# A change to a kernel

A Trainium2 kernel in Tile. Each change is traced through the code before it is run; then its result is given, and at the end why.

## The inputs

From the reference program:

~~~python
D_MODEL = 1024
BATCH = 1
SEQ = 512
DEPTH = 2
GRID_W = 64
CTX_LEN = 256
HEAD_DIM = 64
GROUP_WIDTH = D_MODEL // 4
MIX_WIDTH = 4 * GROUP_WIDTH
S5_WIDTH = GROUP_WIDTH
S5_CH = 16
S5_GROUPS = S5_WIDTH // S5_CH
S5_STATE = 64
NA_HEADS = GROUP_WIDTH // HEAD_DIM
NA_KR = 8
NA_KC = 16
GQA_Q_HEADS = GROUP_WIDTH // HEAD_DIM
GQA_KV_HEADS = max(GQA_Q_HEADS // 2, 1)
GQA_GROUP = GQA_Q_HEADS // GQA_KV_HEADS
GQA_BLOCK = 128
LRU_WIDTH = GROUP_WIDTH
LRU_BLOCKS = GROUP_WIDTH // HEAD_DIM
LRU_BLOCK_DIM = LRU_WIDTH // LRU_BLOCKS
LRU_CONV = 4
LRU_C = 8.0
D_FF = ((8 * D_MODEL // 3 + 127) // 128) * 128
FFN_RES = 0.5
ROPE_BASE = 10000.0
EPS = 1e-6
N_MOD = 9
IN_SPLITS = (S5_WIDTH,
             NA_HEADS * HEAD_DIM, NA_HEADS * HEAD_DIM, NA_HEADS * HEAD_DIM,
             GQA_Q_HEADS * HEAD_DIM, GQA_KV_HEADS * HEAD_DIM, GQA_KV_HEADS * HEAD_DIM,
             LRU_WIDTH, LRU_WIDTH)
IN_COLS = sum(IN_SPLITS)
~~~

The reference program's inputs, by name, type and shape:

~~~text
x: float32 [1, 512, 1024]
c: float32 [1, 1024]
ctx: float32 [1, 256, 1024]
c_ctx: float32 [1024]
w_ada: float32 [2, 1024, 9216]
b_ada: float32 [2, 9216]
g_ffn1: float32 [2, 1024]
w_ffn1_in: float32 [2, 1024, 5632]
w_ffn1_out: float32 [2, 2816, 1024]
g_mix: float32 [2, 1024]
w_in: float32 [2, 1024, 2048]
w_out: float32 [2, 1024, 1024]
s5_lambda_re: float32 [2, 2, 16, 64]
s5_lambda_im: float32 [2, 2, 16, 64]
s5_log_step: float32 [2, 2, 16]
s5_b_re: float32 [2, 2, 16, 64, 16]
s5_b_im: float32 [2, 2, 16, 64, 16]
s5_c_re: float32 [2, 2, 16, 16, 64]
s5_c_im: float32 [2, 2, 16, 16, 64]
s5_d: float32 [2, 256]
s5_w_glu: float32 [2, 256, 256]
na_rpb: float32 [2, 4, 15, 31]
gqa_q_norm: float32 [2, 64]
gqa_k_norm: float32 [2, 64]
lru_conv_w: float32 [2, 4, 256]
lru_conv_b: float32 [2, 256]
lru_w_a: float32 [2, 2, 4, 64, 64]
lru_b_a: float32 [2, 2, 256]
lru_w_x: float32 [2, 2, 4, 64, 64]
lru_b_x: float32 [2, 2, 256]
lru_lambda: float32 [2, 2, 256]
g_ffn2: float32 [2, 1024]
w_ffn2_in: float32 [2, 1024, 5632]
w_ffn2_out: float32 [2, 2816, 1024]
g_final: float32 [1024]
~~~

## The kernel

This version passes the check below. Parts that the changes do not touch are left out, as marked.

~~~python
import math
from contextlib import ExitStack, contextmanager
import numpy as np
import concourse.bass as bass
import concourse.tile as tile
from concourse import mybir
from concourse._compat import with_exitstack
F32 = mybir.dt.float32
F32R = mybir.dt.float32r
AF = mybir.ActivationFunctionType
ALU = mybir.AluOpType
P = 128
D = 1024
NT = D // P
TL = 512
TC = 256
TT = TL + TC
DFF = 2816
NFF = DFF // P
# ... lines 20 to 33 stand in the diff
    def __init__(self, ctx, tc, A, out):
        self.tc, self.nc, self.A, self.out = tc, tc.nc, A, out
        self.ctx = ctx
        ent = ctx.enter_context
        self.const = ent(tc.tile_pool(name="const", bufs=1))
        self.small = ent(tc.tile_pool(name="small", bufs=4))
        self.wraw = ent(tc.tile_pool(name="wraw", bufs=5))
        self.wb = ent(tc.tile_pool(name="wb", bufs=4))
        self.psb = ent(tc.tile_pool(name="psb", bufs=2, space=bass.MemoryType.PSUM))
        self.psm = ent(tc.tile_pool(name="psm", bufs=2, space=bass.MemoryType.PSUM))
        self.dram = ent(tc.tile_pool(name="dram", bufs=1, space=bass.MemoryType.DRAM))
        self.pool = ent(tc.tile_pool(name="p", bufs=1))
        self.uid = 0
        self.held = {}
        self.zs = self.xs = None
        self.room(Z_SLOTS, 0)
    def t(self, tag, dt=F32):
        if tag == "z" and self.zs is None:
            tag = "l"
        if tag in SLOTS:
            return self.pool.tile([P, W], dt, name=self.nm(tag), tag=tag, bufs=SLOTS[tag])
        return {"z": self.zs, "x": self.xs}[tag].tile([P, W], dt, name=self.nm(tag), tag=tag)
    def room(self, z, x):
        for name, n in (("xs", x), ("zs", z)):
            held = self.held.pop(name, None)
            if held:
                held.__exit__(None, None, None)
            setattr(self, name, None)
        for name, n in (("xs", x), ("zs", z)):
            if n:
                self.held[name] = self.tc.tile_pool(name=self.nm(name), bufs=n, reuse_waits="tile")
                setattr(self, name, self.held[name].__enter__())
    def bank(self, name, tag="psm"):
        return self.psm.tile([P, 512], F32, name=self.nm(name), tag=tag)
    def nm(self, s):
        self.uid += 1
        return f"{s}_{self.uid}"
    def setup(self):
        nc, c = self.nc, self.const
        self.ident = c.tile([P, P], F32, name="ident")
        nc.gpsimd.dma_start(self.ident, self.A["k_ident"])
        self.ones = c.tile([P, 1], F32, name="ones")
# ... lines 76 to 78 left out
        self.R = c.tile([P, TT], F32, name="R")
# ... lines 80 to 93 left out
        raws = [[], []]
# ... lines 95 to 106 left out
    def setup_rest(self):
# ... lines 108 to 117 left out
        for t, s in ((self.perm, "k_perm"), (self.bones, "k_bones")):
            nc.sync.dma_start(t, self.A[s])
    def load_rpb(self):
# ... lines 121 to 123 left out
        z = self.const.tile([1, 64], F32, name="zrow")
# ... lines 125 to 127 left out
        nc.sync.dma_start(self.rpb[64:64 + m].unsqueeze(0), self.A["na_rpb"].rearrange("l h a b -> (l h a b)").unsqueeze(0))
# ... lines 129 to 131 left out
    def load_vectors(self, l, names=None):
        nc, A = self.nc, self.A
        pk = self.small.tile([P, TT], F32, name=self.nm("pack"), tag="sq", bufs=2)[:, :P]
        if l < 2:
            q = nc.scalar if l == 0 and names == self.FIRST else nc.sync
            r0 = n = 0 if names == self.FIRST else self.row0[self.ROWS[2][0]]
            for name, r in names:
                src = A[name][l]
# ... lines 140 to 143 left out
            if names == self.REST:
                for i, name in enumerate(("gqa_q_norm", "gqa_k_norm")):
                    for hh in range(2):
                        q.dma_start(pk[n - r0 + i:n - r0 + i + 1, hh * 64:hh * 64 + 64], A[name][l][None, :])
                n += 2
        else:
            r0, n = 0, 24
            nc.scalar.dma_start(pk[0:8, :], A["c"][0].rearrange("(a p) -> a p", p=P))
            nc.scalar.dma_start(pk[8:16, :], A["c_ctx"].rearrange("(a p) -> a p", p=P))
            nc.scalar.dma_start(pk[16:24, :], A["g_final"].rearrange("(a p) -> a p", p=P))
        ps = self.bank("pv", "pst")
# ... lines 155 to 163 stand in the diff
    def load_rows(self, t, b):
        raw = self.t("g")
        src = self.A["x"][0, t * P:(t + 1) * P, :] if t < 4 else self.A["ctx"][0, (t - 4) * P:(t - 3) * P, :]
        self.nc.sync.dma_start(raw[:, :512], src[:, b * 512:(b + 1) * 512])
        return raw
    def transpose_rows(self, raws):
        nc = self.nc
        self.h = []
        for j in range(NT):
            ps = self.psb.tile([P, 1024], F32, name=self.nm("px"), tag="psb")
            for t in range(6):
                o = (j % 4) * P
                nc.tensor.transpose(ps[:, t * P:(t + 1) * P], raws[j // 4][t][:, o:o + P], self.ident)
            h = self.t("e")
            (nc.vector.tensor_copy if j % 2 else nc.scalar.copy)(h[:, :TT], ps[:, :TT])
            self.h.append(h)
            self.sq_tile(j, TT, nc.vector)
    def park(self):
        self.hd = self.dram.tile([NT, P, TT], F32, name=self.nm("hd"))
        for j in range(NT):
# ... lines 184 to 187 left out
    def ada_first(self, q0, groups, tags):
        nc = self.nc
        st, kg = {}, groups // 2
        def rows(k0, part=None):
            src = self.A["w_ada"][0, :, q0 * 512:q0 * 512 + 1024].rearrange("(k p) c -> p k c", p=P)
            for k in range(k0, k0 + 2) if part != 1 else ():
                for q in range(2):
                    st[k, q] = self.t(tags[2 * k + q])[:, :512]
                    nc.sync.dma_start(st[k, q], src[:, k, q * 512:(q + 1) * 512])
            if part == 0:
                return
            if k0 == 0:
                st["ps"] = self.bank("pa")
            ps = st["ps"]
            for k in range(k0, k0 + 2):
                for q in range(2):
                    o = 32 * (q * kg + k % kg)
                    nc.tensor.matmul(ps[o:o + 2, :], lhsT=self.s2[:, k, :], rhs=st[k, q], start=(k < kg), stop=(k >= NT - kg))
            if k0 + 2 == NT:
                done()
        def done():
            ps, arow = st["ps"], self.t("z")[:, :512]
            nc.vector.memset(arow, 0.0)
            for q in range(groups):
                nc.scalar.copy(arow[32 * q:32 * q + 2, :], ps[32 * q:32 * q + 2, :])
            pt = self.bank("pt", "pst")
            for b in range(4):
                nc.tensor.transpose(pt[:, b * P:(b + 1) * P], arow[:, b * P:(b + 1) * P], self.ident)
            src = pt.rearrange("p (b q g r) -> p g q b r", b=4, g=kg, q=4 // kg)[:, :, :2, :, 0:2]
            self.ada_add(0, 4 * q0, [src[:, g] for g in range(kg)])
        return [lambda part=None, k=k: rows(k, part) for k in range(0, NT, 2)]
    def ada_add(self, l, c, parts):
        n = parts[0].shape[1] * parts[0].shape[2]
        out = self.mods[l][:, c:c + n, :].rearrange("p (q b) r -> p q b r", b=parts[0].shape[2])
        bias = self.col(l, "b_ada", c, n).rearrange("p (q b) -> p q b", b=parts[0].shape[2]).unsqueeze(3).to_broadcast(list(out.shape))
        for i, x in enumerate(parts):
# ... lines 224 to 254 stand in the diff
        g = self.col(l, gname, 0, 8).unsqueeze(2).to_broadcast([P, NT, 2])
        self.nc.vector.scalar_tensor_tensor(gs, self.mods[l][:, 8 * mi:8 * mi + 8, :], 1.0, g, ALU.add, ALU.mult)
        return gs
    def gate(self, l, mi, f):
        gt = self.small.tile([P, NT, 2], F32, name=self.nm("gt"), tag="gt", bufs=2)
        self.nc.vector.tensor_scalar_mul(gt, self.mods[l][:, 8 * mi:8 * mi + 8, :], f)
        return gt
    def segs(self, nt):
        return ((0, TL, 0),) if nt == TL else ((0, TL, 0), (TL, TT, 1))
    def hg_shift(self, j, l, mi):
        h, lo = self.hg[j]
        sh = self.mods[l][:, 8 * mi + j, :]
        self.nc.scalar.copy(h[:, 0:2], sh)
        self.nc.vector.tensor_sub(lo[:, 0:2], sh, h[:, 0:2].bitcast(F32))
    def hg_tile(self, j, l, mi, gs, nt):
        nc = self.nc
        if j == 0:
            self.hg, self.sx = [], None
        h, lo = self.t("g", F32R), self.t("g", F32R)
        self.hg.append((h, lo))
        if mi is not None:
            self.hg_shift(j, l, mi)
        for a, b, i in self.segs(nt):
            nc.scalar.activation(h[:, 2 + a:2 + b], self.h[j][:, a:b], AF.Copy, scale=gs[:, j, i:i + 1])
            nc.vector.scalar_tensor_tensor(lo[:, 2 + a:2 + b], self.h[j][:, a:b], gs[:, j, i:i + 1],
                                           h[:, 2 + a:2 + b].bitcast(F32), ALU.mult, ALU.subtract)
        if mi is not None:
            self.sq_tile(j, nt)
    def sq_tile(self, j, nt, eng=None):
# ... lines 284 to 286 left out
        else:
            sq = self.small.tile([P, TT], F32, name=self.nm("sq"), tag="sq", bufs=2)
            nc.scalar.square(sq[:, :nt], self.h[j][:, :nt])
            (eng or nc.gpsimd).tensor_add(self.ssq[:, :nt], self.ssq[:, :nt], sq[:, :nt])
    def exp_small(self, pool, out, x):
        V, sh = self.nc.vector, list(out.shape)
        k, r, p = (pool.tile(sh, F32, name=self.nm(t), tag=t + str(sh[1]), bufs=1) for t in ("ex_k", "ex_r", "ex_p"))
        i = pool.tile(sh, mybir.dt.int32, name=self.nm("ex_i"), tag="ex_i" + str(sh[1]), bufs=1)
        V.tensor_scalar(r, x, -104.0, 89.0, ALU.max, ALU.min)
        V.tensor_scalar(k, r, LOG2E, ROUND, ALU.mult, ALU.add)
        V.tensor_scalar_add(k, k, -ROUND)
        V.tensor_scalar_max(k, k, -127.0)
        for c in (LN2_1, LN2_2):
            V.scalar_tensor_tensor(r, k, -c, r, ALU.mult, ALU.add)
        V.tensor_scalar(p, r, 1.0 / 5040, 1.0 / 720, ALU.mult, ALU.add)
# ... lines 302 to 304 left out
        V.tensor_scalar(i, k, 127.0, 8388608.0, ALU.add, ALU.mult)
        V.tensor_mul(out, p, i.bitcast(F32))
    def rsqrt(self, r, src, scale):
        V, sh = self.nc.vector, list(r.shape)
        v, t = (self.small.tile([P, int(np.prod(sh[1:]))], F32, name=self.nm(x), tag=x + str(len(sh)), bufs=2) for x in ("rs_v", "rs_t"))
# ... lines 310 to 312 left out
        V.tensor_scalar(v, src, scale, EPS, ALU.mult, ALU.add)
        V.tensor_scalar(t.bitcast(I32), v.bitcast(I32), 1, None, ALU.logical_shift_right)
        V.tensor_scalar(r.bitcast(I32), t.bitcast(I32), -1.0, 1597463007.0, ALU.mult, ALU.add)
        for _ in range(3):
            V.scalar_tensor_tensor(t, r, -0.5, r, ALU.mult, ALU.mult)
            V.tensor_mul(t, t, v)
            V.scalar_tensor_tensor(r, t, 1.5, r, ALU.add, ALU.mult)
    def rms_factor(self, nt):
        nc = self.nc
        n = nt // P
        ps = self.bank("pr", "pst")
        for i in range(n):
            nc.tensor.matmul(ps[:, i:i + 1], lhsT=self.ssq[:, i * P:(i + 1) * P], rhs=self.ones, start=True, stop=True)
        r = self.small.tile([P, 8], F32, name=self.nm("r6"), tag="r6")
        self.rsqrt(r[:, :n], ps[:, :n], 1.0 / D)
        for b in range(0, n, 4):
            m = min(4, n - b)
            pb = self.bank("pb", "pst")
            for i in range(m):
# ... lines 332 to 362 stand in the diff
        for k in range(kn):
            xh, xl = xs(k)
            for i, (wt, xt) in enumerate(((hi, xl), (lo, xh), (hi, xh))):
                for dst, (a, b) in chunks:
                    nc.tensor.matmul(dst, lhsT=wt[k], rhs=xt[:, a:b], start=(k == 0 and i == 0),
                                     stop=(k == kn - 1 and i == 2))
    def hgx(self, k):
        return self.hg[k]
# ... lines 371 to 375 left out
    def in_tile(self, w, nt):
        ps = self.psb.tile([P, 1024], F32, name=self.nm("pi"), tag="psb")
        self.mm(self.in_chunks(ps, nt), w, self.hgx, NT)
        return ps
    def in_chunks(self, ps, nt):
        o, m = self.at(nt), nt // 2 + 2
        return (ps[:, o - 2:512], (0, m)), (ps[:, 512:o + nt], (m, nt + 2))
    def in_pair(self, wa, wb, nt, late):
        ps = [self.psb.tile([P, 1024], F32, name=self.nm("pi"), tag="psb") for _ in range(2)]
        for i in (1, 0):
            for p, w in zip(ps, (wa, wb)):
                self.mm(self.in_chunks(p, nt)[i:i + 1], w, self.hgx, NT)
# ... lines 388 to 420 stand in the diff
            tb = self.t("z")
            nc.vector.tensor_copy(bc, pa[:, t0 - 2:t0])
            nc.vector.tensor_mul(ta[:, :nt], pa[:, t0:t0 + nt], self.R[:, :nt])
            for a, b, i in self.segs(nt):
                nc.scalar.activation(ta[:, a:b], ta[:, a:b], AF.Silu, bias=bc[:, i:i + 1])
            for a, b, p in parts:
                nc.vector.tensor_mul(tb[:, a:b], p, self.R[:, a:b])
            for a, b, i in self.segs(nt):
                nc.vector.scalar_tensor_tensor(tb[:, a:b], tb[:, a:b], pb[:, t0 - 2 + i:t0 - 1 + i], ta[:, a:b], ALU.add, ALU.mult)
# ... lines 430 to 436 stand in the diff
                if f == f0 + fn - 1:
# ... lines 438 to 444 stand in the diff
                self.last_group(w_out, f0, fn, raw, u, gate)
                continue
            for j in range(NT):
                if j and j % 2 == 0:
                    raw = self.wload(w_out, f0, fn, j * P)
                w = self.wsplit(raw, fn, (j % 2) * P)
                ps = self.psb.tile([P, 1024], F32, name=self.nm("po"), tag="psb")
                self.mm(self.halves(ps, nt) if nt > TL else ((ps[:, :nt], (0, nt)),), w, lambda k: u[f0 + k], fn)
                self.residual(j, ps, gate, nt)
                if last:
                    finish(j)
            f0 += fn
        for hs in hooks:
            for hk in hs:
                hk()
    def u_parts(self, tb, nt):
        uh = self.t("l", F32R)
        ul = self.t("l", F32R)
        self.nc.scalar.copy(uh[:, :nt], tb)
        self.nc.gpsimd.tensor_sub(ul[:, :nt], tb, uh[:, :nt].bitcast(F32))
        return uh, ul
    LO = W // 2
    def st_tile(self, kk, l, mi, gs, nt):
        nc = self.nc
        if kk == 0:
            self.sx = []
        m, w = nt // 2, nt // 2 + 2
        X = [self.t(self.xtag.pop(0), F32R) for _ in range(7)]
        hi = [x[:, :w] for x in X]
        lo = [x[:, self.LO:self.LO + w] for x in X]
        b11, b12, b21, b22 = (x[:, o:o + w] for x in (self.t("l"), self.t("l" if kk == 3 else "e")) for o in (0, self.LO))
        for j, d0, d1 in ((2 * kk, b11, b12), (2 * kk + 1, b21, b22)):
            nc.gpsimd.tensor_copy(d0[:, 0:2], self.mods[l][:, 8 * mi + j, :])
            nc.gpsimd.memset(d1[:, m:w], 0.0)
            for a, b, i in self.segs(nt):
                for dst, c0, c1 in ((d0[:, 2:w], 0, m), (d1, m, nt)):
                    p, q = max(a, c0), min(b, c1)
                    if p < q:
                        nc.scalar.activation(dst[:, p - c0:q - c0], self.h[j][:, p:q], AF.Copy, scale=gs[:, j, i:i + 1])
        def two(i, x):
            nc.scalar.copy(hi[i], x)
            nc.vector.tensor_sub(lo[i], x, hi[i].bitcast(F32))
        E = nc.vector if kk == 3 else nc.gpsimd
        two(0, b11)
        two(1, b21)
        E.tensor_sub(b11, b12, b11)
        E.tensor_sub(b12, b22, b12)
        two(5, b22)
        E.tensor_sub(b22, b22, b11)
        two(2, b22)
        two(3, b11)
        two(4, b12)
# ... lines 497 to 537 stand in the diff
        V.tensor_add(c11, product(1, w), c21)
        V.tensor_add(c21, product(2, w), c21)
        V.tensor_add(c12, product(3, m), c21[:, :m])
        p = product(4, w)
# ... lines 542 to 554 stand in the diff
    def residual(self, j, ps, gate, nt):
        o = self.at(nt) if nt > TL else 0
        for a, b, i in self.segs(nt):
            self.nc.vector.scalar_tensor_tensor(self.h[j][:, a:b], ps[:, o + a:o + b], gate[:, j, i:i + 1], self.h[j][:, a:b],
                                                ALU.mult, ALU.add)
    def last_group(self, w_out, f0, fn, raw, u, gate):
        self.tok = [[self.t("g")[:, :512] for _ in range(2)] for _ in range(4)]
        ws = []
        H = TL // 2
        for j in range(NT):
            if j and j % 2 == 0:
                raw = self.wload(w_out, f0, fn, j * P)
            ws.append(self.split_kept(raw, fn, j))
        for hf in range(2):
            c = slice(hf * H, hf * H + H)
            for j in range(NT):
                ps = self.bank("po")[:, :H] if j % 2 else self.psb.tile([P, 1024], F32, name=self.nm("po"), tag="psb")[:, :H]
                self.mm(((ps, (c.start, c.stop)),), ws[j], lambda k: u[f0 + k], fn)
                h = self.h[j][:, c]
                self.nc.vector.scalar_tensor_tensor(h, ps, gate[:, j, 0:1], h, ALU.mult, ALU.add)
                self.final_tile(j, hf, c)
                if hf and j == SUMS_AT:
                    self.sums(0, slice(0, H))
                if hf and j == FINAL_AT:
                    self.final(0)
        self.final(1)
# ... lines 581 to 593 stand in the diff
        sq = self.ssq[:, c]
        if j:
            sq = self.small.tile([P, TT], F32, name=self.nm("sq"), tag="sq", bufs=2)[:, c]
        nc.scalar.square(sq, self.h[j][:, c])
        if j and not (end and hf):
            nc.gpsimd.tensor_add(self.ssq[:, c], self.ssq[:, c], sq)
        self.sq = sq
        hs, g = self.t("z")[:, c], self.cols[2][:, 16 + j:17 + j]
        end = end and hf
        if end:
# ... lines 604 to 606 left out
        if end:
            self.sums(hf, c)
        ps = self.bank("pf", "pst")
        for i in range(2):
            nc.tensor.transpose(ps[:, i * P:(i + 1) * P], hs[:, i * P:(i + 1) * P], self.ident)
        for i in range(2):
            (nc.scalar.copy if i or end or not hf else nc.vector.tensor_copy)(self.tok[2 * hf + i][j // 4][:, j % 4 * P:j % 4 * P + P],
                                                                    ps[:, i * P:(i + 1) * P])
    def sums(self, hf, c):
        nc = self.nc
        ps = self.bank("pr", "psm")
        for i in range(2):
            for k, t in enumerate((self.ssq[:, c], self.sq)[:hf + 1]):
                nc.tensor.matmul(ps[:, i:i + 1], lhsT=t[:, i * P:(i + 1) * P], rhs=self.ones, start=(k == 0), stop=(k == hf))
        self.r = self.small.tile([P, 8], F32, name=self.nm("r6"), tag="r6")
# ... lines 622 to 632 left out
LOG2PI = 1.0 / (2.0 * math.pi)
PI_1 = 6.28125
PI_2 = 0.0019340515136718750
PI_3 = 2.0 * math.pi - PI_1 - PI_2
NC5 = 95
AHEAD = 2000
# ... lines 639 to 644 left out
class Mixer:
    def __init__(self, net, l, need_ctx):
        self.n, self.l, self.need_ctx = net, l, need_ctx
        self.nc, self.tc, self.A = net.nc, net.tc, net.A
        self.ntq = TT if need_ctx else TL
        self.Y = [None] * NT
        self.out = {}
        self.parts = {}
    def t(self, tag, dt=F32, w=TT):
        return self.n.t(tag, dt)[:, :w]
    def psb(self, name):
        return self.n.psb.tile([P, 1024], F32, name=self.n.nm(name), tag="psb")
    def small_t(self, w, tag, bufs=6):
        return self.n.small.tile([P, w], F32, name=self.n.nm(tag), tag=tag, bufs=bufs)
    def unit_t(self, tag, bufs=3):
        return self.X.tile([P, TT], F32, name=self.n.nm(tag), tag=tag, bufs=bufs)
    def run(self, w_in, w_out, gate, finish):
        n, nt = self.n, self.ntq
        self.w_in = w_in
# ... lines 664 to 682 stand in the diff
            self.held.__exit__(None, None, None)
        if name:
            self.held = self.tc.tile_pool(name=self.n.nm(name), bufs=1, reuse_waits="tile")
            self.X = self.held.__enter__()
    TILES = ((0, 1, "e", 0), (1, 1, "e", 0), (12, 1, "e", 0), (13, 1, "e", 0), (8, 0, "e", 0), (9, 0, "e", 0),
             (10, 1, "e", 0), (11, 1, "e", 0), (14, 0, "e", 0), (15, 0, "e", 0), (2, 0, "l", -1), (3, 0, "l", -1),
             (4, 1, "l", 1), (5, 1, "l", 1), (6, 1, "l", 1), (7, 1, "l", 1))
    def beside(self):
        self.scratch("x5")
        lru, s5 = self.lru(), self.s5()
        self.units = self.attention()
        step = lambda g, k=1: lambda: [next(g) for _ in range(k)]
        side = {1: [self.s5_in], 2: [step(lru), step(s5)], 3: [step(s5), step(lru)], 4: [step(s5), step(lru, 2)],
                5: [step(s5), step(lru)], 6: [step(s5), step(lru, 2)], 7: [step(s5), step(lru), self.gqa_norm],
                8: [step(s5), self.gqa_scale], 9: [step(s5), self.gqa_turn], 10: [step(s5), self.lru_gate],
                11: [lambda: self.scratch("pp"), step(self.units, FIRST_UNITS)]}
        for i in range(12, 15):
            side[i] = [step(self.units, UNITS[self.l])]
        return side
    def evac(self, ps, nt, tag, way):
        n, nc = self.n, self.nc
        with self.tc.high_priority(offset=AHEAD):
            bc = n.small.tile([P, 2], F32, name=n.nm("bc"), tag="bc")
# ... lines 706 to 708 left out
            if way:
                rows = lambda v: v[:, :TL].rearrange("p (r c) -> p r c", r=8)
                nc.vector.tensor_mul(by_columns(out[:, :TL], way), rows(ps[:, o:o + TL]), rows(n.R))
                if nt > TL:
                    nc.vector.tensor_mul(out[:, TL:nt], ps[:, o + TL:o + nt], n.R[:, TL:nt])
            else:
                nc.vector.tensor_mul(out[:, :nt], ps[:, o:o + nt], n.R[:, :nt])
# ... lines 716 to 718 left out
    def split(self, src, nt, tag="l", slow=False):
        nc = self.nc
        hi, lo = self.t("l", F32R), self.t(tag, F32R)
# ... lines 722 to 727 left out
    def lru(self):
        n, nc, l, A = self.n, self.nc, self.l, self.A
        col = n.col
        wl = []
        for gi, w in enumerate((A["lru_w_a"], A["lru_w_x"])):
# ... lines 733 to 743 left out
        for gi, bn in enumerate(("lru_b_a", "lru_b_x")):
            nc.vector.tensor_scalar_mul(hb[:, 4 * gi:4 * gi + 4], col(l, bn, 0, 4), 0.5)
        self.hl = []
        for ct in range(2):
# ... lines 748 to 755 left out
            st = []
# ... lines 757 to 777 left out
            for dr, (r, i, a, s) in enumerate(st):
                nc.gpsimd.tensor_mul(i, i, r)
                z = (lambda v: v) if dr == 0 else rev
                last = s[:, TT - 1:TT] if dr == 0 else s[:, TL:TL + 1]
# ... lines 782 to 790 left out
        nc, nt = self.nc, self.ntq
# ... lines 792 to 817 left out
        self.nc.tensor.matmul(dst, lhsT=q, rhs=kl[:, a:b], start=True, stop=False)
        self.nc.tensor.matmul(dst, lhsT=q, rhs=kh[:, a:b], start=False, stop=True)
    def softmax(self, p, s, acc, bias=None, r=-1.0):
# ... lines 821 to 824 left out
        nc.vector.tensor_tensor_reduce(p, s, bias, r, 3.0e38, ALU.add, ALU.min, accum_out=mx)
# ... lines 826 to 828 left out
        ps = n.bank("pt", "pst")
# ... lines 830 to 834 left out
        todo, at = [], {}
# ... lines 836 to 853 left out
    def group(self, units, done):
        st = {}
        out = []
        m = len(units)
        for u, (score, blocks, vs) in enumerate(units):
            def first(u=u, score=score):
# ... lines 860 to 862 left out
            def second(u=u, blocks=blocks):
                p = st[u]
                pt = self.unit_t("PT", 4)
# ... lines 866 to 888 left out
        ps = n.bank("py", "pst")
# ... lines 890 to 894 left out
    def ctx_units(self, qs, ks, vs, y, r=lambda qi, hh: -1.0):
# ... lines 896 to 900 left out
                ps = self.psb("pc")
# ... lines 902 to 907 left out
    def gqa_norm(self):
# ... lines 909 to 915 left out
        for i, (src, m) in enumerate(zip(self.gts, self.nts)):
            sq = self.t("l")
# ... lines 918 to 925 left out
        for src, m in zip(self.gts[:2], self.nts):
# ... lines 927 to 934 left out
    def gqa_scale(self):
        n, nc = self.n, self.nc
        src = self.gts[2]
        for a, b, _ in n.segs(TT):
            pb = n.bank("pb", "pst")
# ... lines 940 to 947 left out
        for src in self.gts:
# ... lines 949 to 954 left out
    def stack_q(self, src, nt, scale=1.0, tag="g"):
# ... lines 956 to 964 left out
    def stack_k(self, src, hh, tag="g"):
# ... lines 966 to 984 left out
        n, nc, nt = self.n, self.nc, self.ntq
# ... lines 986 to 998 left out
                ps = self.psb("ps")
# ... lines 1000 to 1012 left out
    def na_gather(self, head):
        nc, d = self.nc, self.n.rpb
        g = self.t("e")
        rows = g[:, :384].rearrange("(c r) x -> r c x", r=8)
# ... lines 1017 to 1020 left out
    def na_bias(self, gs, v):
        G = self.nc.gpsimd
# ... lines 1023 to 1030 left out
        n, nc, nt = self.n, self.nc, self.ntq
# ... lines 1032 to 1056 left out
                ps = self.psb("ps")[:, :512]
# ... lines 1058 to 1085 left out
    def s5(self):
        n, nc, co, X = self.n, self.nc, self.n.s5c[self.l], self.X
        V, G = nc.vector, nc.gpsimd
# ... lines 1089 to 1092 left out
        def first(pr):
# ... lines 1094 to 1146 left out
        for pr in range(9):
            cur = first(pr) if pr < 8 else None
            if prev:
                with self.tc.high_priority(offset=-LAG):
                    second(*prev)
            prev = cur
            yield
        yield
    def s5_glu(self):
        n, nc, l, nt = self.n, self.nc, self.l, self.ntq
        nch = nt // 8
        ys, parts = [], []
        for i in range(2):
# ... lines 1160 to 1164 left out
            parts.append(self.split(z, nt))
            ys.append(z)
        raw = n.wload(self.A["s5_w_glu"][l], 0, 2, 0)
        for m in range(2):
            ps = self.psb("pg")
            n.mm(tuple((ps[:, a:b], (a, b)) for a, b, _ in n.segs(nt)), n.wsplit(raw, 2, m * P), lambda k: parts[k], 2)
            sg = self.t("l")
            nc.scalar.activation(sg[:, :nt], ps[:, :nt], AF.Tanh, scale=0.5)
            nc.gpsimd.tensor_scalar(sg[:, :nt], sg[:, :nt], 0.5, 0.5, ALU.mult, ALU.add)
            nc.gpsimd.tensor_mul(ys[m][:, :nt], ys[m][:, :nt], sg[:, :nt])
            self.Y[m] = ys[m]
    ORDER = (6, 7, 0, 1, 4, 5, 2, 3)
    def part(self, k):
        self.parts[k] = self.split(self.Y[k], self.ntq, "l" if k in (4, 5, 2) else "e" if k == 3 else "g", k in self.ORDER[:4])
    def out_proj(self, w_out, gate, finish):
        n, nt = self.n, self.ntq
# ... lines 1181 to 1189 stand in the diff
                xh, xl = self.parts[k]
                for i, (wt, xt) in enumerate(((hi, xl), (lo, xh), (hi, xh))):
                    for dst, (a, b) in ch:
                        self.nc.tensor.matmul(dst, lhsT=wt[k], rhs=xt[:, a:b], start=(c == 0 and i == 0),
                                              stop=(c == NT - 1 and i == 2))
            n.unpark(j, nt)
            n.residual(j, ps, gate, nt)
            finish(j)
def mixed(units, more):
    for i in range(0, len(more), 2):
        at = MIX_AT + 2 * i
        units[at:at] = more[i:i + 2]
    return units
def rev(ap):
    (p, (st, cnt)) = [list(x) for x in ap.ap]
    return bass.AP(ap.tensor, ap.offset + (cnt - 1) * st, [p, [-st, cnt]])
def by_columns(ap, way):
    st = [list(x) for x in ap.ap]
    return bass.AP(ap.tensor, ap.offset + (504 if way < 0 else 0), [st[0], [1, 8], [8 * way, 64]])
def tables():
# ... lines 1210 to 1226 left out
    for v, (c0, w0) in enumerate(((0, 0), (16, 8), (48, 32))):
# ... lines 1228 to 1243 left out
class S5Coef:
    def __init__(self, net, l):
        self.n, self.l = net, l
        self.nc, self.tc, self.A = net.nc, net.tc, net.A
# ... lines 1248 to 1252 left out
    def steps(self):
        pool = lambda x: self.tc.tile_pool(name=self.n.nm(x), bufs=1, reuse_waits="tile")
        def first():
# ... lines 1256 to 1263 left out
        def last():
# ... lines 1265 to 1267 left out
        st = [first, second, lambda: self.load(0)]
# ... lines 1269 to 1275 left out
    def base(self):
        n, nc, A, l = self.n, self.nc, self.A, self.l
        V = nc.vector
# ... lines 1279 to 1285 left out
        for i, src in enumerate((A["s5_lambda_re"], A["s5_lambda_im"])):
# ... lines 1287 to 1291 left out
        ps = n.bank("pl")
# ... lines 1293 to 1340 left out
        for m in (1, 2, 4):
            t3 = tp[:, :32 * m].rearrange("p (a b) -> p a b", b=32)
            br, bi = (z[:, m].unsqueeze(1).to_broadcast([P, m, 32]) for z in (AR, AI))
            lo, up = slice(1, m + 1), slice(m + 1, 2 * m + 1)
# ... lines 1345 to 1354 left out
    def load(self, d):
        n, nc, A, l = self.n, self.nc, self.A, self.l
        self.B = [self.s("B0", 256), self.s("B1", 256)]
        for i, src in enumerate((A["s5_b_re"], A["s5_b_im"])):
# ... lines 1359 to 1374 left out
        V = nc.vector
        def t(tag):
            return self.W.tile([P, 16, 16], F32, name=n.nm(tag), tag=tag)
# ... lines 1378 to 1392 left out
    def tables(self):
        n, nc = self.n, self.nc
        V, G = nc.vector, nc.gpsimd
        pc, ps_ = (self.W.tile([P, 7, 16], F32, name=n.nm(x), tag=x) for x in ("pwc", "pws"))
# ... lines 1397 to 1407 left out
        c2, s2 = self.s("tc2", 16), self.s("ts2", 16)
# ... lines 1409 to 1413 left out
        for g in range(0, 16, 4):
            tb = [self.W.tile([P, 4, NC5], F32, name=n.nm(x), tag=x) for x in ("tbc", "tbs", "tbt")]
# ... lines 1416 to 1433 left out
            pair = lambda z: z.rearrange("p (a b) c -> p a (b c)", b=2)
            for d in range(2):
                k = 8 * d + g // 2
                for ri in range(2):
                    dst = self.tab[64 * ri:64 * ri + 64, k:k + 2]
# ... lines 1439 to 1441 left out
    def weights(self, g0):
        n, nc = self.n, self.nc
        G = nc.gpsimd
# ... lines 1445 to 1448 left out
        def t(tag):
            return self.W.tile([P, 2, P], F32, name=n.nm(tag), tag=tag)
# ... lines 1451 to 1459 left out
        W = t("ww0")
        combine(W, self.BB, 0, 1)
        ps = n.bank("pw")
        rows = W
        if d == 1:
            rows = t("wr")
            v = [list(x) for x in rows.ap]
            for i in range(2):
                nc.scalar.copy(bass.AP(rows.tensor, rows.offset + i * P + 112, [v[0], [-16, 8], [1, 16]]),
                               W[:, i].rearrange("p (s h) -> p s h", s=8))
        for i in range(2):
            nc.tensor.transpose(ps[:, i * P:(i + 1) * P], rows[:, i], n.ident)
# ... lines 1472 to 1477 left out
        nc.scalar.copy(wt, ps[:, 0:256])
# ... lines 1479 to 1483 left out
    def toeplitz(self):
# ... lines 1485 to 1488 left out
            for s in range(d, 8):
                o = (7 + s if d == 0 else 7 - s) * 16
                nc.sync.dma_start(self.kk[:, :, o:o + 16].rearrange("g h x -> h g x"), K[16 * s:16 * s + 16, 16 * d:16 * d + 16])
        kk = self.kk
        for s in range(8):
            src = bass.AP(kk.tensor, kk.offset + 16 * s, [[240, 16], [3840, 16], [1, P]])
            nc.sync.dma_start(self.td[16 * s:16 * s + 16], src)
ADA_2 = 9
# ... lines 1497 to 1504 stand in the diff
@with_exitstack
def body(ctx: ExitStack, tc: tile.TileContext, A, out):
    n = Net(ctx, tc, A, out)
    n.setup()
    n.s5c = [S5Coef(n, l) for l in range(2)]
    for l in range(2):
        last = l == 1
        hooks = [[] for _ in range(NFF)]
        if l == 0:
            for i, f in enumerate([s for q in (4, 5) for s in n.ada_steps(0, q)]):
                hooks[i].append(f)
            spread(hooks, [s for q in range(6, 18) for s in n.ada_steps(0, q)], 5)
        else:
            spread(hooks, [s for q in range(ADA_2, 18) for s in n.ada_steps(1, q)])
        for i, st in enumerate(n.s5c[l].steps()):
            hooks[S5_FIRST[i] if i < 3 else S5_AT + (i - 3) * S5_BY // 20].append(st)
        st = {}
# ... lines 1522 to 1528 stand in the diff
            else:
                n.hg_tile(j, l, m, st[key], nt)
        n.ffn(l, A["w_ffn1_in"][l], A["w_ffn1_out"][l], lambda: n.gate(l, 2, 0.5), TT, fin, hooks,
              None if l else n.setup_rest)
        n.rms_factor(TT)
        nt = TL if last else TT
        mx = Mixer(n, l, not last)
        mx.run(A["w_in"][l], A["w_out"][l], n.gate(l, 5, 1.0), lambda j: fin(j, l, "ffn2", "g_ffn2", 6, nt))
# ... lines 1537 to 1545 stand in the diff
_INS = ["x", "c", "ctx", "c_ctx", "w_ada", "b_ada", "g_ffn1", "w_ffn1_in", "w_ffn1_out", "g_mix", "w_in", "w_out",
        "s5_lambda_re", "s5_lambda_im", "s5_log_step", "s5_b_re", "s5_b_im", "s5_c_re", "s5_c_im", "s5_d", "s5_w_glu",
        "na_rpb", "gqa_q_norm", "gqa_k_norm", "lru_conv_w", "lru_conv_b", "lru_w_a", "lru_b_a", "lru_w_x", "lru_b_x",
        "lru_lambda", "g_ffn2", "w_ffn2_in", "w_ffn2_out", "g_final"]
def kernel(**inputs):
    import concourse.bacc as bacc
    from concourse.bass_utils import run_bass_kernel_spmd
    nc = bacc.Bacc("TRN2", target_bir_lowering=False, num_devices=1)
    given = {name: np.ascontiguousarray(inputs[name]) for name in _INS}
    given.update(tables())
    arrays, A = {}, {}
    for name, a in given.items():
        arrays[f"in_{name}_dram"] = a
        A[name] = nc.dram_tensor(f"in_{name}_dram", a.shape, mybir.dt.from_np(a.dtype), kind="ExternalInput").ap()
    out = nc.dram_tensor("out_0_dram", (1, TL, D), F32, kind="ExternalOutput").ap()
    with tile.TileContext(nc, schedule_with_timeline_sim=True) as tc:
        body(tc, A, out)
    r = run_bass_kernel_spmd(nc, [arrays], core_ids=[0])
    return r.results[0]["out_0_dram"]
~~~

## The check

Each version is built for the chip and then run in the instruction-level simulator with its race detector on. The run must end, and the outputs must be finite and agree with the reference within bounds. A version can fail by a data race, a semaphore race, a deadlock, NaN or inf, wrong values, a read of memory that it has not written, or a refusal by the build. The simulator fills memory that was never written with NaN and refuses most reads of bytes that still belong to an earlier tile. Tile gives a tile its slot at its first write; tiles of one tag take their slots in the order in which the code first writes them, while other ready work may be reordered; a deadlock over slots is found when the kernel is built.

## Change 1, to the kernel above

~~~diff
--- before.py
+++ after.py
@@ -20,14 +20,13 @@
 EPS = 1e-6
 SLOTS = {"e": 8, "l": 12, "g": 16}
 Z_SLOTS, X_SLOTS = 5, 12
-W_BUFS = {"wh": 4, "wl": 4, "ws": 3}
+W_BUFS = {"wh": 2, "wl": 2, "ws": 1}
 W = TT + 4
 LOG2E = 1.0 / math.log(2.0)
 LN2_1 = 0.693359375
 LN2_2 = math.log(2.0) - LN2_1
 ROUND = 12582912.0
 FF = (4, 4, 4, 4, 3, 3)
-FF_ST = (3, 3, 3, 3, 3, 3, 4)
 FINAL_AT = 2
 SUMS_AT = 1
 class Net:
@@ -155,9 +154,16 @@
         nc.tensor.transpose(ps[:, :n - r0], pk[:n - r0, :], self.ident[:n - r0, :n - r0])
         nc.vector.tensor_copy(self.cols[l][:, r0:n], ps[:, :n - r0])
         if l == 2:
-            self.s2 = self.const.tile([P, NT, 2], F32, name="s2")
+            self.s2w = self.const.tile([P, 2 * NT + 30], F32, name="s2w")
+            nc.vector.memset(self.s2w, 0.0)
+            self.s2 = self.s2w[:, :2 * NT].rearrange("p (k r) -> p k r", r=2)
             for i in range(2):
                 nc.scalar.activation(self.s2[:, :, i], self.cols[2][:, 8 * i:8 * i + 8], AF.Silu)
+            self.sel = self.const.tile([P, 2], F32, name="sel")
+            strips = self.ident.rearrange("p (g x) -> p g x", g=4)[:, :, 0:2]
+            nc.vector.tensor_add(self.sel, strips[:, 0], strips[:, 1])
+            for g in (2, 3):
+                nc.vector.tensor_add(self.sel, self.sel, strips[:, g])
     def col(self, l, name, i=0, n=1):
         o = self.row0[name] + i
         return self.cols[l][:, o:o + n]
@@ -224,31 +230,25 @@
             self.nc.vector.tensor_tensor(out, x, out if i else bias, ALU.add)
     def ada_steps(self, l, q):
         nc = self.nc
-        acc = []
+        st = {}
         def rows(k0):
+            if k0 == 0:
+                st["ps"] = self.bank("pa", "pst")
             for k in range(k0, k0 + 4):
                 if k % 2 == 0:
                     raw = self.wraw.tile([P, 2, 512], F32, name=self.nm("wa"), tag="wraw")
                     nc.sync.dma_start(raw, self.A["w_ada"][l, k * P:(k + 2) * P, q * 512:(q + 1) * 512].rearrange("(k p) c -> p k c", p=P))
-                for r in range(2):
-                    s = self.s2[:, k, r:r + 1]
-                    if k == 0:
-                        acc.append(self.small.tile([P, TT], F32, name=self.nm("acc"), tag="sq", bufs=2)[:, :512])
-                        nc.vector.tensor_scalar_mul(acc[r], raw[:, k % 2], s)
-                    else:
-                        nc.vector.scalar_tensor_tensor(acc[r], raw[:, k % 2], s, acc[r], ALU.mult, ALU.add)
+                o = 32 * (k % 4)
+                nc.tensor.matmul(st["ps"][o:o + 32], lhsT=self.s2w[:, 2 * k:2 * k + 32], rhs=raw[:, k % 2], start=(k < 4), stop=(k >= 4))
             if k0:
                 done()
         def done():
-            ps, arow = self.bank("pa")[:, :256], self.t("z")[:, :256]
-            for i in range(4):
-                nc.tensor.matmul(ps[32 * i:32 * i + 32], lhsT=self.ones.to_broadcast([P, 32]), rhs=acc[i // 2][:, i % 2 * 256:i % 2 * 256 + 256],
-                                 start=True, stop=True)
-            nc.scalar.copy(arow, ps)
-            pt = self.bank("pt", "pst")[:, :256]
-            for b in range(2):
-                nc.tensor.transpose(pt[:, b * P:(b + 1) * P], arow[:, b * P:(b + 1) * P], self.ident)
-            self.ada_add(l, 4 * q, [pt.rearrange("p (b r h x) -> p h b r x", b=2, r=2, h=2)[:, :, :, :, 0]])
+            arow = self.t("z")[:, :512]
+            nc.scalar.copy(arow, st["ps"])
+            pt = self.bank("pt")[:, :8]
+            for b in range(4):
+                nc.tensor.matmul(pt[:, 2 * b:2 * b + 2], lhsT=arow[:, b * P:(b + 1) * P], rhs=self.sel, start=True, stop=True)
+            self.ada_add(l, 4 * q, [pt.rearrange("p (q b r) -> p q b r", q=1, r=2)])
         return [lambda k=k: rows(k) for k in (0, 4)]
     def gain_scale(self, l, gname, mi):
         gs = self.small.tile([P, NT, 2], F32, name=self.nm("gs"), tag="gs", bufs=2)
@@ -332,31 +332,25 @@
                 nc.tensor.matmul(pb[:, i * P:(i + 1) * P], lhsT=r[:, b + i:b + i + 1].to_broadcast([P, P]), rhs=self.ident,
                                  start=True, stop=True)
             nc.scalar.copy(self.R[:, b * P:(b + m) * P], pb[:, :m * P])
-    def wload(self, src, k0, kn, c0, cn=256):
-        step = 2 if kn > 4 else 1
-        out = []
-        for i in range(step):
-            ks = list(range(i, kn, step))
-            raw = self.wraw.tile([P, len(ks), cn], F32, name=self.nm("wr"), tag="wraw")
-            rows = src[k0 * P:(k0 + kn) * P, c0:c0 + cn].rearrange("(k s p) c -> s p k c", p=P, s=step)
-            self.nc.sync.dma_start(raw, rows[i])
-            out.append((raw, ks))
-        return out
+    def wload(self, src, k0, kn, c0, cn=2 * P, apart=False):
+        raw = self.wraw.tile([P, kn, cn], F32, name=self.nm("wr"), tag="wraw")
+        rows = src[k0 * P:(k0 + kn) * P, c0:c0 + cn]
+        if apart:
+            for i, r in enumerate(rows.rearrange("(k s p) c -> s p k c", p=P, s=2)):
+                self.nc.sync.dma_start(raw[:, i * kn // 2:(i + 1) * kn // 2], r)
+        else:
+            self.nc.sync.dma_start(raw, rows.rearrange("(k p) c -> p k c", p=P))
+        return raw
     def wtile(self, tag, dt=F32R):
-        return self.wb.tile([P, 4, P], dt, name=self.nm(tag), tag=tag, bufs=W_BUFS[tag])
+        return self.wb.tile([P, 8, P], dt, name=self.nm(tag), tag=tag, bufs=W_BUFS[tag])
     def two(self, src):
         nc, k = self.nc, src.shape[1]
         hi, lo = (self.wtile(t)[:, :k] for t in ("wh", "wl"))
         nc.scalar.copy(hi, src)
         nc.vector.tensor_sub(lo, src, hi.bitcast(F32))
-        return hi, lo
-    def wsplit(self, raw, kn, o):
-        hi, lo = [None] * kn, [None] * kn
-        for t, ks in raw:
-            h, l = self.two(t[:, :, o:o + P])
-            for i, k in enumerate(ks):
-                hi[k], lo[k] = h[:, i], l[:, i]
-        return hi, lo
+        return [hi[:, i] for i in range(k)], [lo[:, i] for i in range(k)]
+    def wsplit(self, raw, kn, o=0):
+        return self.two(raw[:, :kn, o:o + P])
     def mm(self, chunks, w, xs, kn):
         nc = self.nc
         hi, lo = w
@@ -388,33 +382,31 @@
             if i:
                 late()
         return ps
-    def ffn(self, l, w_in, w_out, gate, nt, finish, hooks=(), late=None, groups=FF):
+    def ffn(self, l, w_in, w_out, gate, nt, finish, hooks=(), late=None):
         nc, tc = self.nc, self.tc
         hooks = list(hooks)
         raws = {}
         def pair(f):
             if f >= NFF:
                 return
-            raws[f] = (self.wload(w_in, 0, NT, f * P), self.wload(w_in, 0, NT, DFF + f * P))
+            raws[f] = [self.wload(w_in, 0, NT, o + f * P, P, bool(self.sx)) for o in (0, DFF)]
         def ff_in(f):
-            if f % 2 == 0:
-                pair(f)
-            ra, rb = raws[f - f % 2]
-            o = (f % 2) * P
+            pair(f)
+            ra, rb = raws.pop(f)
             if self.sx:
-                return self.st_in(ra, rb, o, nt)
+                return self.st_in(ra, rb, nt)
             t0, m = self.at(nt), nt // 2
             if late and f == 0:
-                pa, pb = self.in_pair(self.wsplit(ra, NT, o), self.wsplit(rb, NT, o), nt, late)
+                pa, pb = self.in_pair(self.wsplit(ra, NT), self.wsplit(rb, NT), nt, late)
                 parts = ((0, nt, pb[:, t0:t0 + nt]),)
             else:
-                pa = self.in_tile(self.wsplit(ra, NT, o), nt)
+                pa = self.in_tile(self.wsplit(ra, NT), nt)
                 if f == 0:
                     pb, pc = self.bank("pi"), self.bank("pi")
-                    self.mm(((pb[:, t0 - 2:512], (0, m + 2)), (pc[:, :m], (m + 2, nt + 2))), self.wsplit(rb, NT, o), self.hgx, NT)
+                    self.mm(((pb[:, t0 - 2:512], (0, m + 2)), (pc[:, :m], (m + 2, nt + 2))), self.wsplit(rb, NT), self.hgx, NT)
                     parts = ((0, m, pb[:, t0:512]), (m, nt, pc[:, :m]))
                 else:
-                    pb = self.in_tile(self.wsplit(rb, NT, o), nt)
+                    pb = self.in_tile(self.wsplit(rb, NT), nt)
                     parts = ((0, nt, pb[:, t0:t0 + nt]),)
             bc = self.small.tile([P, 2], F32, name=self.nm("bc"), tag="bc")
             ta = self.t("z")
@@ -430,7 +422,7 @@
             return self.u_parts(tb[:, :nt], nt)
         u = {0: ff_in(0)}
         f0 = 0
-        for gi, fn in enumerate(groups):
+        for gi, fn in enumerate(FF):
             for f in range(f0, f0 + fn):
                 if f + 1 < NFF:
                     u[f + 1] = ff_in(f + 1)
@@ -438,7 +430,7 @@
                     raw = self.wload(w_out, f0, fn, 0)
                 for hk in (hooks.pop(0) if hooks else ()):
                     hk()
-            last = gi == len(groups) - 1
+            last = gi == len(FF) - 1
             if gi == 0:
                 gate = gate()
             if last and not finish:
@@ -497,41 +489,31 @@
         E.tensor_sub(b21, b21, b22)
         two(6, b21)
         self.sx.append(list(zip(hi, lo)))
-    def st_weights(self, ra, rb, o):
+    def st_weights(self, ra, rb):
         G = self.nc.gpsimd
-        a11, a12 = (t[:, :, o:o + P] for t, _ in ra)
-        a21, a22 = (t[:, :, o:o + P] for t, _ in rb)
-        def new():
-            return self.wtile("ws", F32)
-        yield self.two(a11)
-        yield self.two(a12)
-        s1, s2 = new(), new()
+        (a11, a12), (a21, a22) = ((t[:, :4], t[:, 4:]) for t in (ra, rb))
+        def parts(w):
+            hi, lo = self.two(w)
+            for i in range(0, len(hi), 4):
+                yield hi[i:i + 4], lo[i:i + 4]
+        s12 = self.wtile("ws", F32)
+        s2, s1 = s12[:, :4], s12[:, 4:]
+        yield from parts(ra)
         G.tensor_add(s1, a21, a22)
         G.tensor_sub(s2, s1, a11)
-        s4 = new()
-        G.tensor_sub(s4, a12, s2)
-        yield self.two(s2)
-        yield self.two(s1)
-        s3 = new()
-        G.tensor_sub(s3, a11, a21)
-        yield self.two(s3)
-        yield self.two(s4)
-        yield self.two(a22)
-    def st_in(self, ra, rb, o, nt):
+        yield from parts(s12)
+        G.tensor_sub(a11, a11, a21)
+        G.tensor_sub(a12, a12, s2)
+        yield from parts(ra)
+        yield from parts(a22)
+    def st_in(self, ra, rb, nt):
         nc, V = self.nc, self.nc.vector
         m, w = nt // 2, nt // 2 + 2
         ta, tb = self.t("z"), self.t("z")
-        ws = self.st_weights(ra, rb, o)
-        ps = []
+        ws = self.st_weights(ra, rb)
         def product(i, n):
-            if i in (2, 3, 6):
-                dst = self.bank("pi")
-            else:
-                if i in (0, 4):
-                    ps.append(self.psb.tile([P, 1024], F32, name=self.nm("pi"), tag="psb"))
-                dst = ps[-1][:, 512 * (i % 4):512 * (i % 4) + 512]
-            hi, lo = next(ws)
-            self.mm(((dst[:, :n], (0, n)),), ([hi[:, k] for k in range(4)], [lo[:, k] for k in range(4)]), lambda k: self.sx[k][i], 4)
+            dst = self.bank("pi") if i % 2 else self.psb.tile([P, 1024], F32, name=self.nm("pi"), tag="psb")
+            self.mm(((dst[:, :n], (0, n)),), next(ws), lambda k: self.sx[k][i], 4)
             return dst[:, :n]
         c11, c12, c21, c22 = ta[:, :w], ta[:, w:w + m], tb[:, :w], tb[:, w:w + m]
         nc.scalar.copy(c21, product(0, w))
@@ -542,13 +524,12 @@
         V.tensor_add(c21, p, c21)
         V.tensor_add(c22, p[:, :m], c12)
         V.tensor_add(c12, product(5, m), c12)
-        V.tensor_add(c21, product(6, w), c21)
-        R = self.R[:, :nt]
-        a_, b_ = ta[:, 2:2 + nt], tb[:, 2:2 + nt]
-        V.tensor_mul(a_, a_, R)
+        a_, b_, R = ta[:, 2:2 + nt], tb[:, 2:2 + nt], self.R[:, :nt]
+        nc.gpsimd.tensor_mul(a_, a_, R)
         for a, b, i in self.segs(nt):
             nc.scalar.activation(a_[:, a:b], a_[:, a:b], AF.Silu, bias=ta[:, i:i + 1])
-        V.tensor_mul(b_, b_, R)
+        V.tensor_add(c21, product(6, w), c21)
+        nc.gpsimd.tensor_mul(b_, b_, R)
         for a, b, i in self.segs(nt):
             V.scalar_tensor_tensor(b_[:, a:b], b_[:, a:b], tb[:, i:i + 1], a_[:, a:b], ALU.add, ALU.mult)
         return self.u_parts(b_, nt)
@@ -581,13 +562,15 @@
     def split_kept(self, raw, kn, j):
         nc = self.nc
         o = j % 2 * P
-        src = raw[0][0][:, :, o:o + P]
+        src = raw[:, :, o:o + P]
         if j < 2 or j > 5:
-            hi, lo = self.two(src)
+            if j % 2 == 0:
+                self.kept = [self.wtile(t) for t in ("wh", "wl")]
+            hi, lo = (t[:, 4 * (j % 2):4 * (j % 2) + kn] for t in self.kept)
         else:
             hi, lo = (self.t("g", F32R)[:, :kn * P].rearrange("p (k c) -> p k c", k=kn) for _ in range(2))
-            nc.scalar.copy(hi, src)
-            nc.vector.tensor_sub(lo, src, hi.bitcast(F32))
+        nc.scalar.copy(hi, src)
+        nc.vector.tensor_sub(lo, src, hi.bitcast(F32))
         return [hi[:, k] for k in range(kn)], [lo[:, k] for k in range(kn)]
     def final_tile(self, j, hf, c):
         nc, end = self.nc, j == NT - 1
@@ -664,19 +647,17 @@
         n.park()
         side = self.beside()
         for i, (jt, m, tag, way) in enumerate(self.TILES):
-            if i % 2 == 0:
-                with self.tc.high_priority(offset=AHEAD):
-                    raw = n.wload(self.w_in, 0, NT, (jt - jt % 2) * P)
             with self.tc.high_priority(offset=AHEAD):
-                w = n.wsplit(raw, NT, (i % 2) * P)
+                w = n.wsplit(n.wload(self.w_in, 0, NT, jt * P, P), NT)
             self.out[jt] = self.evac(n.in_tile(w, TT if m else nt), TT if m else nt, tag, way)
             for f in side.get(i, ()):
                 f()
         for _ in self.units:
             pass
         self.scratch(None)
-        n.room(0, X_SLOTS)
-        n.xtag = ["g"] * (SLOTS["g"] - 4) + ["x"] * X_SLOTS + ["g"] * 4
+        if self.need_ctx:
+            n.room(0, X_SLOTS)
+            n.xtag = ["g"] * (SLOTS["g"] - 4) + ["x"] * X_SLOTS + ["g"] * 4
         self.out_proj(w_out, gate, finish)
     def scratch(self, name):
         if hasattr(self, "X"):
@@ -1181,9 +1162,7 @@
         for k in self.ORDER[4:]:
             self.part(k)
         for j in range(NT):
-            if j % 2 == 0:
-                raw = n.wload(w_out, 0, NT, j * P)
-            hi, lo = n.wsplit(raw, NT, (j % 2) * P)
+            hi, lo = n.wsplit(n.wload(w_out, 0, NT, j * P, P), NT)
             ps = self.psb("po")
             ch = n.halves(ps, nt) if nt > TL else ((ps[:, :nt], (0, nt)),)
             for c, k in enumerate(self.ORDER):
@@ -1497,8 +1476,9 @@
 S5_FIRST = (1, 1, 4)
 S5_AT = 7
 S5_BY = 13
-def spread(hooks, steps, first=0, groups=FF):
-    ends = [sum(groups[:i + 1]) - 1 for i in range(len(groups))]
+STRASSEN = ((0, "ffn2"),)
+def spread(hooks, steps, first=0):
+    ends = [sum(FF[:i + 1]) - 1 for i in range(len(FF))]
     free = [f for f in range(first, NFF) if f not in ends]
     for i, s in enumerate(steps):
         hooks[free[i * len(free) // len(steps)]].append(s)
@@ -1522,7 +1502,7 @@
         def fin(j, l=l, key="mix", gname="g_mix", m=3, nt=TT):
             if j == 0:
                 st[key] = n.gain_scale(l, gname, m + 1)
-            if key == "ffn2":
+            if (l, key) in STRASSEN:
                 if j % 2:
                     n.st_tile(j // 2, l, m, st[key], nt)
                 n.sq_tile(j, nt)
@@ -1537,9 +1517,9 @@
         n.rms_factor(nt)
         hooks = [[] for _ in range(NFF)]
         if not last:
-            spread(hooks, [s for q in range(ADA_2) for s in n.ada_steps(1, q)], 0, FF_ST)
+            spread(hooks, [s for q in range(ADA_2) for s in n.ada_steps(1, q)])
         end = None if last else lambda j: fin(j, 1, "ffn1", "g_ffn1", 0, TT)
-        n.ffn(l, A["w_ffn2_in"][l], A["w_ffn2_out"][l], lambda: n.gate(l, 8, 0.5), nt, end, hooks, groups=FF_ST)
+        n.ffn(l, A["w_ffn2_in"][l], A["w_ffn2_out"][l], lambda: n.gate(l, 8, 0.5), nt, end, hooks)
         n.room(0 if last else Z_SLOTS, 0)
         if not last:
             n.rms_factor(TT)
~~~

### Trace

1. Hunks in order.
- `W_BUFS`: fewer, wider slots. `FF_ST` dropped.
- `load_vectors`: `s2` becomes a view of `s2w` [P,46]; new `sel` [P,2].
- `ada_steps`: PE accumulation in a "pst" bank, `arow` in "z", `pt` in "psm".
- `wload`/`wtile`/`two`/`wsplit`: one wraw tile per load, weight tiles [P,8,P].
- `ffn`: one load pair per f, groups `FF` everywhere.
- `st_weights`/`st_in`: in-place Strassen sums, new PSUM choice, two multiplies on GpSimd.
- `split_kept`: two js share one wh/wl tile.
- Mixer `run`, `out_proj`: narrower loads; `room(0, X_SLOTS)` only with `need_ctx`.
- `STRASSEN`: only layer 0 ffn2.

2. Space. wh and wl: 4 x 2048 B becomes 2 x 4096 B each, equal. ws: 6144 B becomes 4096 B. wraw: before 4x256x4 = 4096 B; now 8x128x4 = 4096 B for `cn=P`, 4x256x4 = 4096 B for w_out, and 2x512x4 = 4096 B for w_ada. No call has kn=8 with cn=256: the Mixer and `out_proj` pass `P`, and the glu load has kn=2. The new constants take 184 + 8 B before padding, less than ws gives back. Layer 1 keeps 5 z slots (15440 B) where 12 x slots (37056 B) stood. Growth is not positive.

3. `s2w`. Width 2*8+30 = 46. The last slice at k=7 is 14:46, in bounds. `memset` writes all 46 columns, then the two activations fill 0:16 through the view. Columns 16:46 stay zero. `ada_first` still reads `self.s2[:, k, :]` from the same bytes.

4. `ada_steps` matmuls. k=0: strip 0:32, start. k=3: strip 96:128, start. k=4: strip 0:32, no start, stop. k=7: strip 96:128, stop. Does a start clear another strip's sum? The Trainium skill's PSUM page makes the zero region bank x quadrants written, so each strip is its own region. Each strip gets one start and one add. Every one of the 128 rows is written, so `scalar.copy(arow, st["ps"])` reads no unwritten bytes. Rows 2..31 of a strip hold products with neighbouring s2 columns or zeros, all finite. N=512 fp32 is one bank.

5. `sel`. `strips[:, g]` is ident columns 32g and 32g+1, so sel[p,r] = 1 where p%32 == r. `pt[:, 2b:2b+2]` = arow block b transposed times sel: it sums the four strips for row r and multiplies the others by 0. The four starts in one bank clear bits only, and no later add uses them. View q=1, b=4, r=2 gives n=4 and channels 4q..4q+3, with b the 128-column block. The values match the mapping that `ada_add` expects.

6. Can the held "pa" bank deadlock? It occupies one of two "pst" slots from step k0=0 to step k0=4, perhaps several f later. `ada_steps` lists are sequential, so the next "pa" comes after `done()`. Other "pst" users (such as `setup_rest`'s vectors) do not come between those two steps in the code. `pt` now takes "psm", whose users ahead of it in code order, such as `pb`, `pc`, `pi`, do not wait on this ada step. All steps land at hooks of f<22, before `rms_factor`. It closes.

7. Are the gates still ready? Hooks 0..3 carry q=4,5, and `gate()` runs at the end of the first group, f=3, after its hooks. The q=0..8 set for layer 1 is 18 steps over the 22 - 6 = 16 non-end hooks, all emitted before the final group's `finish`.

8. `wload(apart=True)`: `enumerate(rows.rearrange("(k s p) c -> s p k c", ...))` walks s=0,1. i=0 goes to raw[:, 0:4] (k even), i=1 to raw[:, 4:8] (k odd). This is the earlier a11/a12 division. It iterates an access pattern directly where the old code wrote `rows[i]`; whether the builder's object ends that iteration cleanly is not printed, so it stays a small unknown. `bool(self.sx)` is a filled list for layer 0 ffn2 and None after `hg_tile` j=0.

9. `st_weights`. Yields: a11, a12; then s1 = a21+a22, s2 = s1-a11, yield s2, s1; then a11 becomes a11-a21 (s3), a12 becomes a12-s2 (s4), yield s3, s4; then a22. That is 7 yields in the old order, with product i still using `sx[k][i]`. Does the in-place write destroy something needed? a11 is last read by `s2`, emitted earlier, and the first `two(ra)` reads are also earlier; Tile orders write after read. a21 and a22 are not overwritten. Each wh/wl pair serves two products and two slots exist; `s12` has one slot, released after the a12 subtraction, with no cycle.

10. `st_in` PSUM: even products use psb (2 slots), odd use psm (2 slots), n=386 fits a bank. Each is read before the product two further of its tag needs the slot. The multiply on `a_` = ta[:, 2:770] covers c11 and c12; c12's last add is product 5, emitted before it, and product 6 touches only c21. `b_` is multiplied after product 6. `ta`, `tb` and `R` are SBUF, legal for GpSimd.

11. "l" slots with `FF` in layer 0 ffn2. There zs is None, so "z" goes to "l", 12 slots. At f=f0+3: u[f0..f0+3] hold 8, `ff_in(f0+4)` takes ta,tb (10) and uh,ul (12). It fits exactly. Does `arow` make 13? Hooks skip group ends, so `arow` comes at latest at f=f0+2, before `ff_in(f0+4)`; its readers need only a psm bank asked for earlier in code order, so it is released and the request for ul is met. The group's output matmuls need no "l". It closes.

12. Layer 1 ffn2 on the plain path. zs stays from `room(Z_SLOTS, 0)` after layer 0, and the Mixer's scratch pools close before. `hg_tile` takes 2 "g" per j, 16 in all, while `parts` for k=6,7,0,1 hold 4 "g" until the j=7 matmuls. At j=6 the count is 12+4 = 16 and 2 more are wanted before the j=7 matmuls in code order. Is this a deadlock? The j=7 matmuls need wraw, wh/wl, and a psb slot freed by residual 5; none waits on `hg_tile(6)`. Ready work may be scheduled past a blocked write, so those matmuls run and free the 4. "e": `unpark(7)` comes after the j=7 matmuls, which free the k=3 part. No cycle.

13. Plain path values at nt=512: chunk widths require t0=256 (258+256 columns), the same call the Mixer makes with nt=TL. `segs(TL)` uses column 0, which `hg_shift` wrote. `in_pair`, with `late` in layer 0, holds 2 wh and 2 wl, exactly the slots.

14. `split_kept`, kn=3: j=0,1 share tile one at 0:3 and 4:7, j=6,7 tile two. Two slots hold both through both halves. j=2..5 use 8 "g" beside 8 `tok`: 16, with hg free after the last `ff_in`. Only written slices are read.

15. Mixer loads: parity of jt equals parity of i in `TILES`, so column jt*P is the same slice as before.

16. Nothing fails in the printed lines. The riskiest new access is the "g" request of `hg_tile(6)` beside the live parts; it closes because the j=7 matmuls of `out_proj` depend on nothing behind it. The forecast is a pass, with residual doubt on that slot wait and on the iterated access pattern.

Verdict before the run: it passes the check (chance of passing: 83 in 100).

### Result

The version passed the check. It also gave the right result on a Trainium2 chip.

## Why change 1 passed

A near version deadlocked:

~~~text
DeadlockException: Deadlock detected!
Tile wh_4153_26632 (needed by I-26634, InstTensorCopy from kernel.py::349) is waiting for a slot of tag 'wh' of pool 'wb' (bufs=2); all of that tag's slots are held by wh_4138_26602, wh_4140_26606.
If the tiles on a line above must be live at the same time, raise bufs= for their tag or give some of them another tag.
  line 1538, in kernel: with tile.TileContext(nc, schedule_with_timeline_sim=True) as tc:
~~~

From that version to this one:

~~~diff
--- before.py
+++ after.py
@@ -565,6 +565,9 @@
         src = raw[:, :, o:o + P]
         if j < 2 or j > 5:
-            return self.two(src)
-        hi, lo = (self.t("g", F32R)[:, :kn * P].rearrange("p (k c) -> p k c", k=kn) for _ in range(2))
+            if j % 2 == 0:
+                self.kept = [self.wtile(t) for t in ("wh", "wl")]
+            hi, lo = (t[:, 4 * (j % 2):4 * (j % 2) + kn] for t in self.kept)
+        else:
+            hi, lo = (self.t("g", F32R)[:, :kn * P].rearrange("p (k c) -> p k c", k=kn) for _ in range(2))
         nc.scalar.copy(hi, src)
         nc.vector.tensor_sub(lo, src, hi.bitcast(F32))
~~~

The tightest place is `last_group`. It fills `ws` for all eight j before the first output matmul, and both `hf` halves read it, so no kept weight can be freed early. `W_BUFS` gives "wh" and "wl" two slots each.

j = 2..5 go to "g", so j = 0, 1, 6, 7 must fit those two slots. `if j % 2 == 0:` takes one [P,8,P] tile of each tag per pair, and `t[:, 4 * (j % 2):4 * (j % 2) + kn]` puts the odd j in the upper half. With kn = 3 the slices are 0:3 and 4:7. That makes two tiles for two slots.

The near version's `return self.two(src)` took a whole pair for each j: four "wh" tiles for two slots. The message shows `wh_4153_26632` waiting while `wh_4138_26602` and `wh_4140_26606` hold the slots. Counting names between them (three `wr` tiles and eight "g" tiles, 4142 to 4152) puts the holders at j = 0 and 1 and the waiter at j = 6. The j = 0 holder is freed only after the second half's j = 0 matmuls, whose "psb" tile is first written behind the first half's j = 6 tile, and the j = 6 matmuls need the very split that waits; the j = 1 holder waits in the same way, through "psm", on j = 7.

The deciding rule comes from the message and the code: tiles live together need as many slots as there are tiles.

The trace in hindsight. Step 14 decided it: it counted two kept tiles for two slots through both halves. Step 16 instead ranked `hg_tile(6)` as riskiest; the near run failed on "wh".

Step 9 is false at "Each wh/wl pair serves two products": `parts(a22)` splits four blocks and yields once, so the four pairs serve 2, 2, 2 and 1 products.

Step 12 rested on left-out lines for `unpark` and on a guess about the scheduler; the build settles that no slot cycle exists there. Step 8's doubt about iterating the rearranged pattern is settled too: it builds and gives right values. Step 6 leaned on left-out `setup_rest` lines. The chip run also gave the right result.

To carry over. When a change makes a weight tile wider and cuts its `bufs`, count the tiles of that tag which a keep-everything loop such as `last_group` must hold live together until their last readers. Check that the code really packs two users into each wider tile.
